# A change to a kernel

A Trainium2 kernel in raw Bass. Each change is traced through the code before it is run; then its result is given, and at the end why.

## The inputs

From the reference program:

~~~python
D_MODEL = 2048
BATCH = 1
SEQ = 256
DEPTH = 1
MIX_WIDTH = D_MODEL
MLA_WIDTH = D_MODEL // 2
HGRN_WIDTH = MIX_WIDTH - MLA_WIDTH
MLA_HEADS = 8
MLA_V_DIM = MLA_WIDTH // MLA_HEADS
MLA_NOPE_DIM = 128
MLA_ROPE_DIM = 64
MLA_Q_RANK = D_MODEL // 4
MLA_KV_RANK = D_MODEL // 8
ROPE_BASE = 10000.0
Q_BLOCK = 128
HGRN_HEADS = 8
HGRN_KEY_DIM = 128
HGRN_VAL_DIM = HGRN_WIDTH // HGRN_HEADS
HGRN_QK_WIDTH = HGRN_HEADS * HGRN_KEY_DIM
HGRN_CHUNK = 64
D_FF = 4 * D_MODEL
NORM_EPS = 1e-6
N_MOD = 6
IN_WIDTH = MLA_Q_RANK + MLA_KV_RANK + MLA_ROPE_DIM + 3 * HGRN_QK_WIDTH + 2 * HGRN_WIDTH
GRID_W = 64
WIN_R = 8
WIN_C = 16
ATTN_HEADS = 8
HEAD_DIM = 128
D_ATTN = ATTN_HEADS * HEAD_DIM
D_CONV = D_MODEL // 2
CONV_WIDTH = 31
CONV_PAD = CONV_WIDTH // 2
D_FF_2 = -(-8 * D_MODEL // (3 * 256)) * 256
EPS = 1e-6
IN_SPLITS = [D_ATTN, D_ATTN, D_ATTN, D_CONV, D_CONV, D_MODEL, D_MODEL]
N_IN = sum(IN_SPLITS)
_drawn_inputs = setup_inputs
def setup_inputs(seed=0):
    out = dict(first_inputs(seed))
    for name, value in second_inputs(seed + 1).items():
        if name != "x":
            out[name + "_2"] = value
    return out
def setup_inputs(seed=0):
    import zlib
    import numpy as np
    out = dict(_drawn_inputs(seed))
    spreads = {}
    factors = {'post_mix_g': 2.77,
     'pre_mlp_g': 2.831,
     'post_mlp_g': 2.819,
     'q_norm_g': 8.0,
     'kv_norm_g': 5.683,
     'hgrn_norm_g': 12.739,
     'hgrn_lb_logits_fwd': 3.093,
     'hgrn_lb_logits_bwd': 3.414,
     'rpb_2': 2.677,
     'conv_ln_b_2': 3.74,
     'b_dw_2': 2.782}
    for name, (base, spread) in spreads.items():
        noise = np.random.default_rng([zlib.crc32(name.encode()), seed]).standard_normal(out[name].shape)
        drawn = base * np.exp(spread * noise) if base else spread * noise
        out[name] = __import__('jax').numpy.asarray(drawn.astype(out[name].dtype))
    for name, factor in factors.items():
        out[name] = (out[name] * factor).astype(out[name].dtype)
    return out
~~~

## The kernel

This version passes the check below. Parts that the changes do not touch are left out, as marked.

~~~python
from contextlib import ExitStack
import numpy as np
import concourse.bass as bass
from concourse import mybir
F32 = mybir.dt.float32
F32R = mybir.dt.float32r
I32 = mybir.dt.int32
U8 = mybir.dt.uint8
ALU = mybir.AluOpType
ACT = mybir.ActivationFunctionType
AX = mybir.AxisListType
P = 128
T = 256
D = 2048
DT = D // P
HEADS = 8
KT = 4
CW = 256
NK = 2
NW = 512
SLOTS = 4
MW = 1024
# ... lines 23 to 31 left out
OPENING_GROUPS = 2 * DT // 8
# ... lines 33 to 39 left out
N_MOD = 6
# ... lines 41 to 48 left out
ROUND_TAPS = 10, 4, 17
# ... lines 50 to 61 left out
C_IDENT, C_FLIP, C_RT, C_WIN, C_FREQ, C_HEAD = 0, 128, 256, 320, 384, 385
C_STRIPS = C_HEAD + 2 * HEADS
C_COLS = C_STRIPS + 1
STRIP = 32
STRIPS = P // STRIP
# ... lines 67 to 101 left out
    def __init__(self, w, act, row_tile=0, row_tiles=DT, col0=0, width=CW, tiles=(0, P), out=None,
                 kind="plain", step=CW, tmp=None):
        self.w, self.act, self.row_tile, self.row_tiles = w, act, row_tile, row_tiles
        self.col0, self.width, self.tiles, self.out, self.kind = col0, width, tiles, out, kind
        self.step, self.tmp = step, tmp
        self.by_token = kind.startswith("tokens")
        depth = NK if self.by_token else KT
        self.chunks = [(k, min(depth, row_tiles - k)) for k in range(0, row_tiles, depth)]
class Phase:
    def __init__(self, name, iters, body, side=(), outer=False):
        self.name, self.iters, self.body, self.side = name, iters, body, list(side)
        self.chunks = [(b, k0, kn) for b, (lin, _, _) in enumerate(body) for k0, kn in lin.chunks]
        if outer:
            self.chunks.sort(key=lambda c: c[1])
        self.n_chunks = len(self.chunks)
        self.n_panels = len(body)
        self.slot_uses = [sum(j % SLOTS == s for j in range(self.n_chunks)) for s in range(SLOTS)]
# ... lines 119 to 122 left out
    for ph in phases:
        ph.piece0 = pieces
# ... lines 125 to 129 left out
    for ph in phases:
        ph.chunk0, ph.use0, ph.panel0, ph.extra0, ph.half0 = chunks, list(uses), panels, extras, halves
        ph.last_before = list(last)
        for s in range(SLOTS):
            uses[s] += ph.slot_uses[s] * ph.iters
        ph.n_extra = sum(EXTRA[lin.kind] for lin, _, _ in ph.body)
# ... lines 136 to 143 left out
def build(nc, d, out):
    ctx = ExitStack()
    with ctx:
        at = [-(-nc.sbuf_base // 32) * 32]
        SBUF_END = nc.sbuf_usable_end
        def place(name, shape, dt, offset=None):
            size = int(np.prod(shape[1:])) * {F32: 4, F32R: 4, I32: 4, U8: 1}[dt]
            size = -(-size // 32) * 32
            if offset is None:
                offset = at[0]
                at[0] += size
            assert offset + size <= SBUF_END, (name, offset, size)
            return nc.alloc_sbuf_tensor_at(name, shape, dt, offset=offset)
        def sem(name):
            return ctx.enter_context(nc.semaphore(name))
# ... lines 159 to 167 left out
        big = at[0]
# ... lines 169 to 173 left out
        ones = place("ones", [P, P], F32)
        silu_c = place("silu_c", [P, 2 * DT], F32)
        mods = place("mods", [P, N_MOD * DT], F32)
# ... lines 177 to 184 left out
        gate_col = place("gate_col", [P, DT], F32)
# ... lines 186 to 193 left out
        size_tile = T * 4
        ps = ctx.enter_context(nc.psum_tensor("ps", [P, 8, 512], F32))
        ident = consts[:, C_IDENT:C_IDENT + P]
# ... lines 197 to 200 left out
        mod_acc_2 = place("mod_acc_2", [P, 2, MW], F32, big + 48 * size_tile)
        mod_acc = place("mod_acc", [P, 2, MW], F32, big + 64 * size_tile)
# ... lines 203 to 223 left out
        ang = place("ang", [P, 3, T], F32, big + 90 * size_tile)
        pos_i = place("pos_i", [P, T], I32, big + 93 * size_tile)
# ... lines 226 to 231 stand in the diff
        xh_1 = place("xh_1", [P, 2, D], F32, big)
        row_1 = place("row_1", [P, D], F32, big + 16 * size_tile)
        ff_half = D_FF // 2 // P
        ff1 = place("ff1", [P, ff_half, 2, T], F32R, big)
        y_2 = place("y_2", [P, 2, D], F32, big + 2 * ff_half * size_tile)
        row_2 = place("row_2", [P, D], F32, big + (2 * ff_half + DT + 4) * size_tile)
# ... lines 238 to 248 left out
        y_3 = place("y_3", [P, 2, D], F32, big + 16 * size_tile)
        row_3 = place("row_3", [P, D], F32, big + 32 * size_tile)
# ... lines 251 to 254 left out
        y_4 = place("y_4", [P, 2, D], F32, acts_at)
        row_4 = place("row_4", [P, D], F32, big + 2 * (D_FF2 // P) * size_tile)
# ... lines 257 to 272 left out
        w_or = lin(d["w_out"][0], acts[:, HEADS:], row_tile=HEADS, row_tiles=HEADS, width=NW, step=NW,
                   kind="tokens_add")
# ... lines 275 to 315 left out
        landed = [sem(f"landed{s}") for s in range(SLOTS)]
# ... lines 317 to 323 left out
        row_out = sem("row_out")
        mod_landed = [sem(f"mod_landed{s}") for s in range(MOD_SLOTS)]
# ... lines 326 to 331 stand in the diff
        sigmoid_ready = sem("sigmoid_ready")
        def chunk_seq(ph, it, j):
            return ph.chunk0 + it * ph.n_chunks + j
        def freed(ph, it, j, first):
            if j >= SLOTS:
                return chunk_seq(ph, it, j - SLOTS) + 1
            if first:
                before = ph.last_before[j % SLOTS]
                return None if before is None else before + 1
            return chunk_seq(ph, it - 1, max(i for i in range(ph.n_chunks) if i % SLOTS == j % SLOTS)) + 1
        IDLE_BANK = 2 * ((by_name["w_or"].panel0 + 2) % 2)
# ... lines 343 to 348 left out
        def side_all(name):
            ph = by_name[name]
            return ph.piece0 + len(ph.side) * ph.iters
# ... lines 352 to 370 left out
        def column(name, i=0, n=1):
            return cols[:, COLUMN[name] + i:COLUMN[name] + i + n]
        def latent_gain(k):
            return column("q_norm_g", k) if k < 4 else column("kv_norm_g", k - 4)
        class Count:
            def __init__(self, sem_, base=0):
                self.sem, self.base = sem_, base
# ... lines 378 to 382 left out
        def count(name, steps):
            if name not in shared:
                shared[name] = [sem(name), 0]
            c = Count(*shared[name])
            shared[name][1] += steps
            return c
        class Split:
            def __init__(self, src, tiles, dst):
                self.src, self.tiles, self.dst = src, tiles, dst
                self.hi = count("split_hi", tiles // 2)
                self.lo = count("split_lo", tiles // 2)
        class Attention:
            def __init__(self, v, v_tok, prob, prob_t, dst, scale, bias=None, lag=1):
                self.dst = dst
                self.lag = lag
                self.v, self.v_tok, self.prob, self.prob_t = v, v_tok, prob, prob_t
                self.scale, self.bias = scale, bias
                self.v_turned = count("att_v_turned", UNITS)
                self.v_moved = count("att_v_moved", 4)
                self.scores = count("att_scores", UNITS)
                self.biased = count("att_biased", UNITS if bias is not None else 0)
                self.maxed = count("att_maxed", 2 * UNITS)
                self.exped = count("att_exped", UNITS)
                self.inverted = count("att_inverted", UNITS)
                self.normed = count("att_normed", UNITS)
                self.turned = count("att_turned", UNITS)
                self.moved = count("att_moved", UNITS)
                self.out = count("att_out", HEADS)
# ... lines 411 to 421 stand in the diff
                self.weighed = count("y_weighed", 5 if partial else 4)
                self.stat = count("y_stat", 6)
                self.added = count("x_added", 8)
                self.crossed = count("y_crossed", 8 if stream else 0)
                self.power = count("w_squared", 8 if stream else 0)
        class Turn:
            def __init__(self, xh, gain, shift=None, parked=None, halves=2):
                self.xh, self.gain, self.shift, self.parked = xh, gain, shift, parked
                self.squared = count("x_squared", 8 if halves == 1 else 0)
                self.stat = count("x_stat", 3 * halves)
                self.scaled = count("xh_scaled", 8)
                self.turned = count("xh_turned", DT)
                self.ring = count("h_ring", DT if shift else 0)
                self.hi = count("h_high", DT)
                self.lo = count("h_low", DT)
# ... lines 437 to 452 stand in the diff
        def weighed(o, half, b):
            cut = slice(b * NW, (b + 1) * NW)
            if o is o_1:
                return xh_1[:, half, cut]
            if o.partial and b == D // NW - 1:
                return o.row[:, half * NW:(half + 1) * NW]
            return o.y[:, half, cut]
        def weighed_at(o, b, half):
            ph = by_name["out_2"]
            if b < D // NW - 1:
# ... lines 463 to 472 left out
        c_sig, c_silu = map(sem, ("c_sig", "c_silu"))
        lb_diff, lb_sig, f_sig, lb_done, f_done, k_done, ksum_done, q_done = map(
            sem, ("lb_diff", "lb_sig", "f_sig", "lb_done", "f_done", "k_done", "ksum_done", "q_done"))
        diag_mm, diag_moved = map(sem, ("diag_mm", "diag_moved"))
# ... lines 477 to 479 left out
        ho_mm, ho_moved, ho_sq, ho_sum, hg_sig, hg_gate, h_out, h_hi, h_lo = map(
            sem, ("ho_mm", "ho_moved", "ho_sq", "ho_sum", "hg_sig", "hg_gate", "h_out", "h_hi", "h_lo"))
# ... lines 482 to 490 left out
        gate_ready, out_stored = map(sem, ("gate_ready", "out_stored"))
# ... lines 492 to 494 left out
        def _(sp):
# ... lines 496 to 526 left out
            def side(ph, it, n, section, r, i):
                slot = (ph.piece0 + n) % MOD_SLOTS
                if ph.piece0 + n >= MOD_SLOTS:
                    sp.wait_ge(side_products, piece_seq(ph, it, n) - (MOD_SLOTS - 1))
# ... lines 531 to 554 left out
            for g in range(8):
                half, quarter = divmod(g, 4)
                cut = slice(quarter * NW, (quarter + 1) * NW)
                sp.wait_ge(*o_4.added(g + 1))
                sp.dma_start(out[0, half * P:(half + 1) * P, cut], y_4[:, half, cut]).then_inc(out_stored, 16)
            sp.wait_ge(out_stored, 8 * 16)
        @block.gpsimd
        def _(pool):
# ... lines 563 to 565 left out
            pool.dma_start(pos_i[ROPE:P, :],
                           d["positions"][0:1, :].to_broadcast([ROPE, T])).then_inc(pos_landed, 16)
            ph = phases[0]
            for j in range(ph.n_chunks):
# ... lines 570 to 573 left out
                if j >= SLOTS:
                    pool.wait_ge(lo_ready, j - SLOTS + 1)
                pool.dma_start(wide[0][:, j % SLOTS, 0:kn, 0:lin_.width],
# ... lines 577 to 582 stand in the diff
            for k in range(DT):
                if k >= 4:
                    pool.wait_ge(*t_2.lo(k - 3))
# ... lines 586 to 591 stand in the diff
                for i in range(GRID_ROWS):
                    src = bass.AP(d["rpb_2"].tensor,
                                  (i - r + WIN_R - 1) * RPB_W + WIN_C - 1 - (GRID_W - 1),
# ... lines 595 to 600 left out
            pool.dma_start(row_3[:, :], d["mix_post_g_2"][0:1, :].to_broadcast([P, D])).then_inc(row_3_landed, 16)
            pool.wait_ge(extra, extra_all("gate_up"))
            pool.dma_start(row_4[:, :], d["ffn_post_g_2"][0:1, :].to_broadcast([P, D])).then_inc(row_4_landed, 16)
        @block.tensor
        def _(pe):
            def panel(ph, it, b, first):
# ... lines 607 to 611 left out
                for j in ids:
# ... lines 613 to 617 left out
                    for k in range(kn):
# ... lines 619 to 625 left out
                        for n, low in order:
                            c, bank = lin_.tiles[n], 2 * pair + n
                            if low:
                                mm = pe.matmul(ps[:, bank, 0:T], w_lo[:, slot, k, c:c + P], lin_.act[:, kk, 0, :],
                                               start=False, stop=at_last and n == 0, skip_group_check=True)
                            else:
                                mm = pe.matmul(ps[:, bank, :], w_hi[:, slot, k, c:c + P], lin_.act[:, kk, :, :],
                                               start=at_first, stop=at_last and n == 1, skip_group_check=True)
                    mm.then_inc(chunk_used, 1)
                    beside(ph, j, first)
            def token_chunk(ph, j, halves=(0, 1)):
# ... lines 637 to 641 left out
                for k in range(kn):
                    at_first, at_last = j == ids[0] and k == 0, j == ids[-1] and k == kn - 1
                    hi, lo = (wide[i][:, slot, k, 0:lin_.width] for i in (1, 2))
                    for half in halves:
# ... lines 646 to 649 left out
                        mm = pe.matmul(o, a_lo, hi, start=False, stop=at_last, skip_group_check=True)
                if halves[-1] == 1:
                    mm.then_inc(chunk_used, 1)
                elif j == ids[-1]:
                    mm.then_inc(last_of[ph.name].first_half.sem, 1)
            def token_panel(ph, b):
                lin_ = ph.body[b][0]
                seq = panel_seq(ph, 0, b)
                if ph.name == "in_v":
                    pe.wait_ge(mods_done, OPENING_GROUPS)
# ... lines 660 to 673 left out
            def turn(t, tiles):
                for k in tiles:
# ... lines 676 to 678 left out
                    for half in (range(2) if k >= 4 else (1,)):
                        c = k % 2 * T + half * P
                        mm = pe.transpose(ps[:, 4 + k // 2 % 4, c:c + P], t.xh[:, half, k * P:(k + 1) * P], ident)
                    mm.then_inc(t.turned.sem, 1)
            def turn_first(t):
# ... lines 684 to 694 stand in the diff
                "uq": lambda k: (lat_lo, 6), "up_0": t_2.lo, "in_c": t_3.lo, "gate_up": t_4.lo,
                "w_oa": att1.lo, "w_or": lambda k: (h_lo, -(-k // 4)), "att_o": att2.lo,
                "conv_o": lambda k: s_conv.lo(k // 2), "out_2": lambda k: s_merged.lo(k // 2),
                "down_0": relu_tiles("up_0"), "down_1": relu_tiles("up_1"),
# ... lines 699 to 701 left out
            def turn_values(tiles, done):
                for i in range(2 * HEADS):
                    half, h = divmod(i, HEADS)
                    pe.transpose(ps[:, 4 + i // 4, (i % 4) * P:(i % 4 + 1) * P],
                                 tiles[:, h, half * P:(half + 1) * P], ident).then_inc(done.sem, 1)
            def attention_step(a, scores, u):
                def pv(h):
# ... lines 709 to 711 left out
                    for s in range(2):
                        mm = pe.matmul(ps[:, 7, 0:T], a.v_tok[:, s, h, :], a.prob_t[:, h % 2, s, :],
                                       start=s == 0, stop=s == 1)
                    mm.then_inc(a.out.sem, 1)
# ... lines 716 to 720 left out
                if 0 <= v < UNITS:
# ... lines 722 to 724 left out
                    for s in range(2):
                        mm = pe.transpose(ps[:, 6, s * P:(s + 1) * P],
                                          a.prob[:, v % 2, s * P:(s + 1) * P], ident)
                    mm.then_inc(a.turned.sem, 1)
# ... lines 729 to 738 left out
            def beside(ph, j, first):
# ... lines 740 to 742 left out
                if ph.name == "in_f":
# ... lines 744 to 748 left out
                        turn_values(att1.v, att1.v_turned)
                    if j == 11:
# ... lines 751 to 775 stand in the diff
                    pe.wait_ge(summed, summed_all("in_v2"))
                if ph.name == "in_g" and j % 3 == 2 and (j + 1) // 3 < ATT_STEPS:
# ... lines 778 to 780 left out
                if ph.name == "att_o" and 1 <= j <= 4:
                    for k in (2 * j - 2, 2 * j - 1):
                        pe.wait_ge(ln_sq, k + 1)
                        pe.matmul(ps[:, 5, 0:T], ones[:, :], ring[:, k % 4, :], start=k == 0,
                                  stop=k == HEADS - 1).then_inc(ln_mm, 1)
            def turn_vectors(tiles):
                for t in tiles:
# ... lines 788 to 799 stand in the diff
                              skip_group_check=True)
            def scale_piece(block, p):
# ... lines 802 to 807 left out
                for k in range(rows):
                    turn, strip = divmod(rows * p + k, STRIPS)
                    c = DT + rows * p + k
                    mm = pe.matmul(ps[strip * STRIP:(strip + 1) * STRIP, 6, 0:w],
# ... lines 812 to 814 left out
                mm.then_inc(scale_used, 1)
            def block_columns(block):
# ... lines 817 to 825 left out
                for i in range(tiles):
                    mm = pe.matmul(ps[:, 7, i:i + 1], scale_rows[:, i * P:(i + 1) * P],
                                   consts[:, C_STRIPS:C_STRIPS + 1], start=False, stop=True, skip_group_check=True)
                if block == BLOCKS - 1:
                    mm.then_inc(mod_mm, OPENING_GROUPS)
                else:
                    mm.then_inc(opening_mm, 1)
            def turn_x(half):
                for quarter in range(4):
# ... lines 835 to 837 left out
                    for i in range(4):
                        k = 4 * quarter + i
                        mm = pe.transpose(ps[:, quarter, i * P:(i + 1) * P],
                                          t_1.xh[:, half, k * P:(k + 1) * P], ident)
                    mm.then_inc(t_1.turned.sem, 2)
# ... lines 843 to 879 left out
            def turn_latent():
                pe.wait_ge(summed, 3)
                pe.wait_ge(lat_scaled, 4)
                for k in range(7):
                    for half in range(2):
                        src = q_tok[:, half, k * P:(k + 1) * P] if k < 4 else \
                            kv_tok[:, half, (0, P, P + ROPE)[k - 4]:(P, 2 * P, 2 * P + ROPE)[k - 4]]
                        mm = pe.transpose(ps[:, k % 4, k // 4 * T + half * P:k // 4 * T + (half + 1) * P], src, ident)
                mm.then_inc(lat_turned, 1)
# ... lines 889 to 902 left out
            def diagonal():
                pe.wait_ge(summed, summed_all("in_f"))
                pe.wait_ge(mods_done, 8)
                pe.wait_ge(ksum_done, 1)
                for h in range(HEADS):
                    for half in range(2):
                        i = 2 * h + half
                        cut = slice(half * P, (half + 1) * P)
                        pe.matmul(ps[:, 4 + i // 4, (i % 4) * P:(i % 4 + 1) * P], qb[:, h, cut],
# ... lines 912 to 917 stand in the diff
                    pe.wait_ge(q_done, 2)
                if 4 <= g < 4 + N_STEPS:
# ... lines 920 to 928 left out
            def level_step(step):
# ... lines 930 to 934 left out
                for i in range(2 * HEADS):
# ... lines 936 to 938 left out
                    mm = pe.matmul(o, kk[:, h, half * P:(half + 1) * P], q_[:, :, 1 - way, :],
                                   start=True, stop=True)
                mm.then_inc(level_mm, 1)
# ... lines 942 to 950 left out
            def outputs():
                pe.wait_ge(off_moved, 4)
                for h in range(HEADS):
                    for t in range(2):
                        o = ps[:, 4 + h // 2, (h % 2) * T + t * P:(h % 2) * T + (t + 1) * P]
                        pe.matmul(o, hv_tok[:, t, h, :], a_diag[:, h, t, :], start=True, stop=False)
                        mm = pe.matmul(o, hv_tok[:, 1 - t, h, :], a_off[:, 1 - t, h, :], start=False, stop=True)
                    mm.then_inc(ho_mm, 1)
            def sum_heads():
                for h in range(HEADS):
# ... lines 961 to 964 left out
                    mm = pe.matmul(ps[0:HEADS, 4, 0:T], sel, kf[:, h, :], start=h == 0, stop=h == HEADS - 1)
                mm.then_inc(ho_sum, 1)
            def spread_heads():
                pe.wait_ge(*ho_stat(3))
                pe.wait_ge(ho_moved, 4)
                for h in range(HEADS):
                    mm = pe.matmul(ps[:, 4 + h // 2, (h % 2) * T:(h % 2 + 1) * T],
                                   consts[0:HEADS, C_IDENT + h:C_IDENT + h + 1].to_broadcast([HEADS, P]),
                                   rstd_h, start=True, stop=True)
# ... lines 974 to 984 stand in the diff
                pe.wait_ge(summed, summed_all("down_1") - 1)
                keep_warm(2 * ((by_name["down_1"].panel0 + 2) % 2), 2)
                turn_first(t_3)
                keep_warm(2 * ((by_name["down_1"].panel0 + 2) % 2), 8)
# ... lines 989 to 996 left out
            def before_att_o():
                pe.wait_ge(conv_step, TAPS * HEADS)
                pe.wait_ge(*att2.lo(HEADS))
                for k in range(HEADS):
                    mm = pe.matmul(ps[:, 4, 0:T], ones[:, :], zc[:, k, :], start=k == 0, stop=k == HEADS - 1)
                mm.then_inc(ln_mm, 1)
# ... lines 1003 to 1026 left out
        def _(act):
# ... lines 1028 to 1109 left out
            def weighed_square(o, b, half, after=None):
                last = b == D // NW - 1
                act.wait_ge(*o.squared(after if after is not None else 2 * b + 4 if o.partial else 2 * b + 3 + half))
# ... lines 1113 to 1136 left out
            def latent_high():
                act.wait_ge(lat_turned, 1)
                for k in LATENT_ORDER:
                    src = ps[:, k % 4, k // 4 * T:(k // 4 + 1) * T]
                    if k == 6:
# ... lines 1142 to 1151 stand in the diff
                    yield i, half, slice(quarter * NW, (quarter + 1) * NW)
            def turn_norm(t):
# ... lines 1154 to 1188 left out
            def turn_high(t, tiles):
                for k in tiles:
                    src = ps[:, 4 + k // 2 % 4, k % 2 * T:(k % 2 + 1) * T]
                    act.wait_ge(*t.turned((k | 1) + 1))
                    if t.shift is not None:
                        tile, c0 = t.shift
                        if k == 0:
                            act.wait_ge(mods_done, 10)
# ... lines 1197 to 1199 left out
                    else:
                        act.activation(acts[:, k, 0, :], src, ACT.Identity,
                                       scale=t.gain[:, k:k + 1]).then_inc(t.hi.sem, 1)
# ... lines 1203 to 1205 left out
            def split_tiles(s, first, end):
                for k in range(first, end, 2):
                    act.copy(s.dst[:, k:k + 2, 0, :], s.src[:, k:k + 2, :]).then_inc(s.hi.sem, 1)
            def move_values(tok, turned, moved):
                flat = tok.rearrange("p s h d -> p (s h d)")
                for i in range(4):
                    act.wait_ge(*turned(4 * i + 4))
                    act.copy(flat[:, i * 512:(i + 1) * 512], ps[:, 4 + i, :]).then_inc(moved.sem, 1)
            def attention_step(a, u):
                if u < UNITS:
                    act.wait_ge(*a.maxed(2 * u + 2))
                    if u >= 2:
                        act.wait_ge(*a.turned(u - 1))
# ... lines 1219 to 1222 left out
                if 2 <= u < UNITS + 2:
                    v = u - 2
                    h, half = divmod(v, 2)
                    act.wait_ge(*a.turned(v + 1))
# ... lines 1227 to 1230 left out
                if u >= 4 and u % 2 == 0 and (u - 4) // 2 < HEADS:
                    h = (u - 4) // 2
                    act.wait_ge(*a.out(h + 1))
                    act.copy(a.dst[:, h, 0, :], ps[:, 7, 0:T]).then_inc(a.hi.sem, 1)
            def beside(ph, it, j, first):
# ... lines 1236 to 1240 left out
                if ph.name == "in_f":
                    if j == 12:
                        move_values(att1.v_tok[:], att1.v_turned, att1.v_moved)
# ... lines 1244 to 1258 stand in the diff
                    weighed_square(o, 2, 1, 6)
                if ph.name == "in_g" and j % 3 == 2 and (j - 2) // 3 < ATT_STEPS:
                    attention_step(att2, (j - 2) // 3)
                if ph.name == "att_o":
# ... lines 1263 to 1272 left out
                    if j in (12, 13):
                        for k in range(4 * j - 48, 4 * j - 44):
                            act.wait_ge(ln_norm, k + 1)
                            act.activation(cb[:, k, :], zc[:, k, :], ACT.Sigmoid,
                                           bias=column("conv_ln_b_2", k)).then_inc(ln_sig, 1)
# ... lines 1278 to 1291 left out
            def start():
                move_vectors([0])
                act.wait_ge(cols_moved, 1)
                act.activation(silu_c[:, 0:DT], column("c", 0, DT), ACT.Sigmoid).then_inc(c_sig, 1)
# ... lines 1296 to 1298 left out
                for half in range(2):
                    for quarter in range(4):
                        act.wait_ge(*t_1.turned(8 * half + 2 * quarter + 2))
# ... lines 1302 to 1418 left out
        def _(dve):
            count = [0]
            def link(ins):
                ins.then_inc(dve_chain, 1)
                count[0] += 1
                dve.wait_ge(dve_chain, count[0])
# ... lines 1425 to 1436 left out
            def beside(ph, it, j, first):
# ... lines 1438 to 1442 left out
                if ph.name == "in_f":
                    if 4 <= j < 9:
# ... lines 1445 to 1460 stand in the diff
                if ph.name == "in_v2" and j % 2 == 1:
                    bias_step((j - 1) // 2)
# ... lines 1463 to 1470 left out
                if ph.name in ("in_qk", "in_v2", "in_g"):
                    round_ = ("in_qk", "in_v2", "in_g").index(ph.name)
                    taps, before = ROUND_TAPS[round_], sum(ROUND_TAPS[:round_])
# ... lines 1474 to 1478 left out
            def modulation(ph, it, first, n, section, r, i):
# ... lines 1480 to 1482 left out
                acc = (mod_acc_2 if section == 2 else mod_acc)[:, i, :]
# ... lines 1484 to 1486 left out
                else:
                    dve.wait_ge(side_products, piece_seq(ph, it, n) - 1)
                    ins = dve.scalar_tensor_tensor(acc, mod_w[:, slot, :], c, acc, ALU.mult, ALU.add)
                ins.then_inc(side_products, 1)
            def convolution(tile, n, done):
                tap = (PAD, *range(PAD), *range(PAD + 1, TAPS))[n]
                shift = tap - PAD
                to, end = max(0, -shift), min(T, T - shift)
# ... lines 1495 to 1660 left out
            def turn_low(o, t, before, ph):
                for k in range(DT + 2):
# ... lines 1663 to 1667 left out
                    if k >= 2:
                        n = k - 2
                        src = ps[:, 4 + n // 2 % 4, n % 2 * T:(n % 2 + 1) * T]
                        if t.shift is not None:
                            dve.wait_ge(*t.ring(n + 1))
                            less = ring[:, n % 4, :]
                        dve.wait_ge(*t.hi((n | 1) + 1))
                        if t.shift is None:
                            less = acts[:, n, 0, :].bitcast(F32)
# ... lines 1677 to 1680 left out
            def boundary(o, t, before, ph):
# ... lines 1682 to 1694 left out
                if o.partial:
                    weigh_last(o, before, 1)
                dve.wait_ge(*o.squared(8))
                half_root(y_sums, y_root, o.stat, 1)
                if not o.partial:
                    weigh_last(o, before, 1)
# ... lines 1701 to 1703 left out
                residual(o, before, x_tok, 1, [0])
                half_inverse(x_root, t.stat, 1)
# ... lines 1706 to 1712 stand in the diff
            def finish(o, ph):
                for half in range(2):
# ... lines 1715 to 1738 left out
            def scale_gain(name, scale):
                dve.scalar_tensor_tensor(gains[:, :], mods[:, scale * DT:(scale + 1) * DT], 1.0,
                                         column(name, 0, DT), ALU.add, ALU.mult).then_inc(gains_ready, 1)
                dve.wait_ge(gains_ready, BLOCKS + 1)
            def gate_gain(name, gate):
                dve.tensor_tensor(gate_col[:, :], mods[:, gate * DT:(gate + 1) * DT],
                                  column(name, 0, DT), ALU.mult).then_inc(gate_ready, 1)
# ... lines 1746 to 1750 left out
            def attention_step(a, u):
                if u < UNITS:
                    dve.wait_ge(*a.scores(u + 1))
                    src = ps[:, 4 + u % 2, 0:T]
                    if a.bias is not None:
                        if u >= 2:
                            dve.wait_ge(*a.turned(u - 1))
# ... lines 1758 to 1788 left out
            def layer_norm_step(j):
# ... lines 1790 to 1803 left out
                if 10 <= j <= 11:
                    for k in range(4 * j - 40, 4 * j - 36):
                        dve.scalar_tensor_tensor(zc[:, k, :], zc[:, k, :], column("conv_ln_g_2", k), rstd[:, :],
                                                 ALU.mult, ALU.mult).then_inc(ln_norm, 1)
                if j in (13, 14):
                    for k in range(4 * j - 52, 4 * j - 48):
                        dve.wait_ge(ln_sig, k + 1)
                        dve.wait_ge(ln_norm, k + 1)
                        dve.scalar_tensor_tensor(zc[:, k, :], zc[:, k, :], column("conv_ln_b_2", k), cb[:, k, :],
                                                 ALU.add, ALU.mult).then_inc(ln_norm, 1)
# ... lines 1814 to 1825 stand in the diff
                dve.wait_ge(c_sig, 1)
                dve.tensor_tensor(silu_c[:, DT:2 * DT], silu_c[:, 0:DT], column("c", 0, DT),
# ... lines 1828 to 1855 left out
            def shift_piece(block, p):
# ... lines 1857 to 1860 left out
                acc = mod_acc[:, 0, block % 2 * NW:block % 2 * NW + width]
# ... lines 1862 to 1872 left out
            def take_block(block):
# ... lines 1874 to 1876 left out
                if last:
                    dve.wait_ge(mod_mm, OPENING_GROUPS)
# ... lines 1879 to 1881 left out
                                       column("b_mod", DT + t0, tiles), ALU.add))
                moved = dve.tensor_tensor(mods[:, k], ps[:, 7, 4:4 + tiles], column("b_mod", t0, tiles), ALU.add)
                if last:
                    moved.then_inc(mods_done, OPENING_GROUPS)
                    dve.wait_ge(mods_done, OPENING_GROUPS)
# ... lines 1887 to 1889 left out
                dve.scalar_tensor_tensor(gains[:, k], mods[:, DT + t0:DT + t0 + tiles], 1.0,
                                         column("pre_mix_g", t0, tiles), ALU.add, ALU.mult).then_inc(gains_ready, 1)
# ... lines 1892 to 1907 left out
            def forget_step(j):
# ... lines 1909 to 1924 left out
                if j == 44:
                    dve.wait_ge(k_done, 2)
# ... lines 1927 to 1932 stand in the diff
                    dve.tensor_tensor(hq[:, :, :], hq[:, :, :], hf[:, :, :], ALU.mult).then_inc(q_done, 1)
                    dve.wait_ge(q_done, 2)
# ... lines 1935 to 1940 left out
                if g == 26:
                    dve.wait_ge(ho_sum, 1)
# ... lines 1943 to 1945 left out
                if g == 29:
                    dve.wait_ge(hg_gate, 1)
                    for i in range(2):
                        heads, banks = slice(4 * i, 4 * i + 4), slice(4 + 2 * i, 6 + 2 * i)
                        dve.wait_ge(ho_sum, 2 + i)
                        dve.scalar_tensor_tensor(qb[:, heads, :], qb[:, heads, :], column("hgrn_norm_g"),
                                                 ps[:, banks, :].rearrange("p b (h t) -> p (b h) t", t=T),
                                                 ALU.mult, ALU.mult).then_inc(h_out, 1)
                        dve.wait_ge(h_out, 2 * i + 1)
                        dve.tensor_tensor(qb[:, heads, :], qb[:, heads, :], hg[:, heads, :],
                                          ALU.mult).then_inc(h_out, 1)
                        dve.wait_ge(h_out, 2 * i + 2)
# ... lines 1958 to 2079 left out
    before = None
    for ph, after in zip(phases, [*phases[1:], None]):
# ... lines 2082 to 2086 left out
        before = (ph, ph.iters - 1, last, ph.iters == 1)
# ... lines 2088 to 2121 left out
~~~

## The check

Each version is built for the chip and then run in the instruction-level simulator with its race detector on. The run must end, and the outputs must be finite and agree with the reference within bounds. A version can fail by a data race, a semaphore race, a deadlock, NaN or inf, wrong values, a read of memory that it has not written, or a refusal by the build. The simulator fills memory that was never written with NaN and refuses most reads of bytes that still belong to an earlier tile. The race detector takes semaphore waits and drains, with what follows from them, as order. Queue order serves between TensorE's matmuls and transposes, except in the row-tile case below; on another engine it does not order a compute instruction's write after an earlier compute instruction's read, whatever the distance. It also counts as data races, when nothing orders them, two engines on one PSUM bank and 32-partition quadrant, reads included; two matmuls from different row tiles of one tiling mode into one bank and quadrant; and two Pool instructions in which different Q7 cores both read or both write the same 16 partitions, the cores being counted from each operand's start partition. A wait on an engine's compute instruction covers its earlier compute instructions. Most reads of SBUF or PSUM bytes last written under another tensor's name are refused, padding included.

## Change 1, to the kernel above

~~~diff
--- before.py
+++ after.py
@@ -226,6 +226,7 @@
         prob1 = place("prob1", [P, 2, T], F32, big + 88 * size_tile)
         prob1_t = place("prob1_t", [P, 2, 2, T], F32, big + 90 * size_tile)
         rot = place("rot", [P, 2, T], F32, big + 94 * size_tile)
+        mod_rows = place("mod_rows", [P, NW], F32, big + 94 * size_tile)
         hg = place("hg", [P, HEADS, T], F32, big + 88 * size_tile)
         kr = ring[:, 2, :]
         y_1 = place("y_1", [P, 2, D], F32, acts_at)
@@ -326,6 +327,9 @@
         more_landed = [sem(f"more_landed{s}") for s in range(MOD_SLOTS)]
         side_products = sem("side_products")
         mod_mm = sem("mod_mm")
+        rows_summed, rows_kept = sem("rows_summed"), sem("rows_kept")
+        gate_stored, row_1_landed, row_2_landed = map(sem, ("gate_stored", "row_1_landed", "row_2_landed"))
+        gate_row = nc.dram_tensor("gate_row", (2, D), F32, kind="Internal").ap()
         opening_mm, opening_mods = sem("opening_mm"), sem("opening_mods")
         mods_done = sem("mods_done")
         extra = sem("extra")
@@ -411,11 +415,9 @@
                 self.hi = count("att_hi", HEADS)
                 self.lo = count("att_lo", HEADS)
         class Tokens:
-            def __init__(self, y, row, gain=None, partial=False, row_landed=None, stream=True):
-                self.y, self.row, self.gain, self.partial, self.stream = y, row, gain, partial, stream
-                self.row_mm = count("row_mm", 1 if row_landed is None else 0)
-                self.row_moved = count("row_moved", 4 if row_landed is None else 0)
-                self.row_ready = self.row_moved(4) if row_landed is None else (row_landed, 16)
+            def __init__(self, y, row, row_landed, partial=False, stream=True):
+                self.y, self.row, self.partial, self.stream = y, row, partial, stream
+                self.row_ready = (row_landed, 16)
                 self.first_half = count("first_half", 1)
                 self.half_added = count("y_half_added", 1 if partial else 0)
                 self.squared = count("y_squared", 8)
@@ -437,16 +439,16 @@
         row_3_landed, row_4_landed = sem("row_3_landed"), sem("row_4_landed")
         t_1 = Turn(xh_0, gains, (mods, 0), x_turned, 1)
         att1 = Attention(kv1[:, :, 1, :], v1_tok, prob1, prob1_t, att_out, MLA_SCALE, lag=2)
-        o_1 = Tokens(y_1, row_1, gate_col, True)
+        o_1 = Tokens(y_1, row_1, row_1_landed, True)
         t_2 = Turn(xh_1, gains, (mods, 3 * DT))
-        o_2 = Tokens(y_2, row_2, gate_col, True)
+        o_2 = Tokens(y_2, row_2, row_2_landed, True)
         t_3 = Turn(y_2, column("mix_pre_g_2", 0, DT))
         att2 = Attention(None, v2_tok, prob2, prob2_t, heads_2, NA_SCALE, bias, lag=2)
         s_conv = Split(zc, HEADS, acts[:, HEADS:2 * HEADS])
         s_merged = Split(gate2, DT, acts)
-        o_3 = Tokens(y_3, row_3, row_landed=row_3_landed)
+        o_3 = Tokens(y_3, row_3, row_3_landed)
         t_4 = Turn(y_3, column("ffn_pre_g_2", 0, DT))
-        o_4 = Tokens(y_4, row_4, row_landed=row_4_landed, stream=False)
+        o_4 = Tokens(y_4, row_4, row_4_landed, stream=False)
         last_of = {"w_or": o_1, "down_1": o_2, "out_2": o_3, "down_2": o_4}
         by_tokens = {"w_oa": o_1, "w_or": o_1, "down_0": o_2, "down_1": o_2, "out_2": o_3, "down_2": o_4}
         ADDED = (0, 0), (1, 0), (0, 1), (1, 1), (0, 2), (1, 2), (0, 3), (1, 3)
@@ -577,6 +579,14 @@
                                lin_.w[k0 * P:(k0 + kn) * P,
                                       p0 * lin_.step + lin_.col0:p0 * lin_.step + lin_.col0 + lin_.width]
                                .rearrange("(k p) n -> p k n", p=P)).then_inc(first_landed[j % SLOTS], 16)
+            def gate_to_row(n, row, landed):
+                pool.wait_ge(gate_ready, n + 1)
+                pool.dma_start(gate_row[n, :].rearrange("(k p) -> p k", p=P), gate_col[:, :], allow_slow_non_contiguous=True).then_inc(gate_stored, 16)
+                pool.wait_ge(gate_stored, 16 * (n + 1))
+                if n == 0:
+                    pool.wait_ge(ho_sum, 1)
+                pool.dma_start(row[:, :], gate_row[n:n + 1, :].to_broadcast([P, D])).then_inc(landed, 16)
+            gate_to_row(0, row_1, row_1_landed)
             tile, c0 = t_2.shift
             pool.wait_ge(mods_done, 10)
             pool.wait_ge(*o_1.power(8))
@@ -586,6 +596,7 @@
                 pool.wait_ge(*t_2.hi(k + 1))
                 pool.tensor_scalar(ring[:, k % 4, :], acts[:, k, 0, :].bitcast(F32), tile[:, c0 + k:c0 + k + 1], None,
                                    ALU.subtract).then_inc(t_2.ring.sem, 1)
+            gate_to_row(1, row_2, row_2_landed)
             pool.wait_ge(summed, summed_all("down_1"))
             pool.wait_ge(*t_3.turned(DT))
             for r in range(GRID_ROWS):
@@ -684,11 +695,6 @@
                 for k in range(4):
                     pe.wait_ge(*t.scaled(1))
                     pe.transpose(ps[:, 4 + k // 2 % 4, k % 2 * T:k % 2 * T + P], t.xh[:, 0, k * P:(k + 1) * P], ident)
-            def spread_row(o):
-                for k in range(DT):
-                    mm = pe.matmul(ps[:, 4 + k // 4, (k % 4) * P:(k % 4 + 1) * P],
-                                   o.gain[:, k:k + 1].to_broadcast([P, P]), ident, start=True, stop=True)
-                mm.then_inc(o.row_mm.sem, 1)
             def relu_tiles(name):
                 return lambda k: (extra, by_name[name].extra0 + 3 * (k // 2))
             ready = {
@@ -751,25 +757,26 @@
                         pe.wait_ge(*att1.v_moved(4))
                     if 11 <= j < 11 + ATT_STEPS:
                         attention_step(att1, scores_1, j - 11)
-                    if j in (31, 32):
+                    if j == 31:
                         pe.wait_ge(*att1.lo(HEADS))
                         pe.wait_ge(side_products, ph.piece0 + 17)
-                        sum_mods(mod_acc_2, [j - 31], 5)
+                        sum_rows(mod_acc_2)
+                    if j == 34:
+                        turn_rows(1, 5)
                     if j == 47:
                         pe.wait_ge(side_products, side_all("in_f"))
-                        sum_mods(mod_acc, [0, 1])
+                        sum_rows(mod_acc)
                 if ph.name in ("in_hg", "w_oa"):
                     hgrn_step(j if ph.name == "in_hg" else by_name["in_hg"].n_chunks + j)
-                if ph.name == "w_or" and j == 3:
-                    pe.wait_ge(gate_ready, 1)
-                    pe.wait_ge(h_out, 2)
-                    spread_row(o_1)
-                if ph.name == "down_0" and j in (1, 2):
+                if ph.name == "w_or" and j == 11:
+                    pe.wait_ge(h_out, 4)
+                    pe.wait_ge(side_products, side_all("w_or"))
+                    sum_rows(mod_acc)
+                if ph.name == "down_0" and j == 1:
                     pe.wait_ge(side_products, side_all("up_0"))
-                    sum_mods(mod_acc, [j - 1])
-                if ph.name == "down_0" and j == 10:
-                    pe.wait_ge(gate_ready, 2)
-                    spread_row(o_2)
+                    sum_rows(mod_acc)
+                if ph.name == "down_0" and j == 3:
+                    turn_rows(4, 5)
                 if ph.name == "in_v2" and j % 2 == 1 and j < 13:
                     bias_step((j + 3) // 2)
                 if ph.name == "in_g" and j == 8:
@@ -788,12 +795,17 @@
                     rows = min(P, N_COLUMNS - t * P)
                     pe.transpose(ps[:, 4 + t // 4, (t % 4) * P:(t % 4) * P + rows], v_rows[0:rows, t, :],
                                  consts[0:rows, C_IDENT:C_IDENT + rows]).then_inc(cols_turned, 1)
-            def sum_mods(acc, groups, bank=4):
-                for g in groups:
-                    for i in range(8):
-                        mm = pe.matmul(ps[:, bank, 8 * g + i:8 * g + i + 1], acc[:, g, i * P:(i + 1) * P],
-                                       ones[:, 0:1], start=True, stop=True)
-                    mm.then_inc(mod_mm, 1)
+            def sum_rows(acc):
+                sums = acc[:].rearrange("p g n -> p (g n)")
+                for i in range(STRIPS):
+                    mm = pe.matmul(ps[i * STRIP:(i + 1) * STRIP, 4, :], ones[:, 0:STRIP],
+                                   sums[:, i * NW:(i + 1) * NW], start=True, stop=True)
+                mm.then_inc(rows_summed, 1)
+            def turn_rows(n, bank):
+                pe.wait_ge(rows_kept, n)
+                for i in range(NW // P):
+                    mm = pe.transpose(ps[:, bank, i * P:(i + 1) * P], mod_rows[:, i * P:(i + 1) * P], ident)
+                mm.then_inc(mod_mm, 2)
             def keep_warm(bank, n):
                 for _ in range(n):
                     pe.matmul(ps[:, bank, 128:384], ident, consts[:, C_IDENT:C_IDENT + 2 * P], start=True, stop=True,
@@ -912,6 +924,8 @@
                                   hq[:, h, cut], start=True, stop=True).then_inc(diag_mm, 1)
             def hgrn_step(g):
                 if g == 1:
+                    turn_rows(2, 5)
+                if g == 2:
                     diagonal()
                 if g == 4:
                     pe.wait_ge(diag_moved, 4)
@@ -974,11 +988,11 @@
                     if h % 4 == 3:
                         mm.then_inc(ho_sum, 1)
             def before_up_0():
-                pe.wait_ge(side_products, side_all("w_or"))
                 pe.wait_ge(summed, summed_all("w_or") - 1)
-                sum_mods(mod_acc, [0, 1], IDLE_BANK)
+                turn_rows(3, IDLE_BANK)
+                keep_warm(IDLE_BANK + 1, 2)
                 turn_first(t_2)
-                keep_warm(IDLE_BANK + 1, 6)
+                keep_warm(IDLE_BANK + 1, 8)
                 turn(t_2, range(8))
                 pe.wait_ge(mods_done, 10)
             def before_in_c():
@@ -1142,10 +1156,10 @@
                         act.copy(kr[ROPE:P, :], src[ROPE:P]).then_inc(kr_moved, 1)
                     else:
                         act.activation(lat[:, k, 0, :], src, ACT.Identity, scale=latent_gain(k)).then_inc(lat_hi, 1)
-            def keep_row(o):
-                for i in range(4):
-                    act.wait_ge(*o.row_mm(1))
-                    act.copy(o.row[:, i * NW:(i + 1) * NW], ps[:, 4 + i, :]).then_inc(o.row_moved.sem, 1)
+            def keep_rows(n):
+                act.wait_ge(rows_summed, n)
+                act.wait_ge(mod_mm, OPENING_GROUPS + 2 * (n - 1))
+                act.copy(mod_rows[:, :], ps[:, 4, :]).then_inc(rows_kept, 1)
             def pieces():
                 for i in range(8):
                     quarter, half = divmod(i, 2)
@@ -1244,15 +1258,19 @@
                     if 14 <= j < 14 + ATT_STEPS:
                         attention_step(att1, j - 14)
                     forget_step(j)
+                    if j == 36:
+                        keep_rows(1)
+                if ph.name == "in_hg" and j == 0:
+                    keep_rows(2)
                 if ph.name in ("in_hg", "w_oa"):
                     hgrn_step(j if ph.name == "in_hg" else by_name["in_hg"].n_chunks + j)
                 if ph.name == "w_or":
-                    if j == 6:
-                        keep_row(o_1)
                     if j == 12:
                         load_root()
-                if ph.name == "down_0" and j == 16:
-                    keep_row(o_2)
+                    if j == 15:
+                        keep_rows(3)
+                if ph.name == "down_0" and j == 5:
+                    keep_rows(4)
                 if (ph.name, j) in (("down_1", 57), ("out_2", 28)):
                     o = by_tokens[ph.name]
                     weighed_square(o, 2, 0, 6)
@@ -1445,16 +1463,15 @@
                         rope(j - 4)
                     if 14 <= j < 14 + ATT_STEPS:
                         attention_step(att1, j - 14)
-                    if j == 36:
-                        take_mods(2, 4, 5)
+                    if j == 38:
+                        take_mods(4, 5)
                         gate_gain("post_mix_g", 2)
                     forget_step(j)
-                if ph.name == "in_hg" and j == 0:
-                    take_mods(2, 6)
                 if ph.name == "down_1" and j == 56:
                     weighing(o_2, 2)
                 if ph.name == "down_0" and j == 7:
-                    take_mods(2, 10)
+                    take_mods(10, 5)
+                    dve.wait_ge(gate_stored, 16)
                     gate_gain("post_mlp_g", 5)
                 if ph.name in ("in_hg", "w_oa"):
                     hgrn_step(j if ph.name == "in_hg" else by_name["in_hg"].n_chunks + j)
@@ -1706,7 +1723,7 @@
                 residual(o, before, x_tok, 0, [1])
                 residual(o, before, x_tok, 1, [1])
                 if ph.name == "up_0":
-                    take_mods(2, 8, IDLE_BANK)
+                    take_mods(8, IDLE_BANK)
                     scale_gain("pre_mlp_g", 4)
                 remainder(ph, 0, 0)
                 turn_low(o, t, before, ph)
@@ -1814,12 +1831,14 @@
                 if j == 15:
                     dve.wait_ge(ln_norm, 2 * HEADS)
                     split_tiles(s_conv, 0, 4)
-            def take_mods(groups, before, bank=4):
-                dve.wait_ge(mod_mm, before + groups)
+            def take_mods(before, bank):
+                dve.wait_ge(mod_mm, before + 2)
                 at_ = 8 * before
-                dve.tensor_tensor(mods[:, at_:at_ + 8 * groups], ps[:, bank, 0:8 * groups],
-                                  column("b_mod", at_, 8 * groups), ALU.add).then_inc(mods_done, groups)
-                dve.wait_ge(mods_done, before + groups)
+                turned = ps[:, bank, :].rearrange("p (i j s) -> p j i s", j=STRIPS, s=STRIP)[:, :, :, 0]
+                to, less = (c.rearrange("p (j i) -> p j i", j=STRIPS)
+                            for c in (mods[:, at_:at_ + DT], column("b_mod", at_, DT)))
+                dve.tensor_tensor(to, turned, less, ALU.add).then_inc(mods_done, 2)
+                dve.wait_ge(mods_done, before + 2)
             def start():
                 dve.memset(spare[:, :], 1.0).then_inc(const_set, 1)
                 dve.memset(ones[:, :], 1.0).then_inc(const_set, 1)
@@ -1927,6 +1946,7 @@
                     dve.tensor_tensor(qb[:, :, :], kf[:, :, :], kb[:, :, :], ALU.add).then_inc(ksum_done, 1)
             def hgrn_step(g):
                 if g == 4:
+                    take_mods(6, 5)
                     dve.wait_ge(diag_mm, 16)
                     dve.tensor_tensor(qb[:, :, :], hq[:, :, :], hb[:, :, :], ALU.mult).then_inc(q_done, 1)
                     dve.wait_ge(q_done, 1)
~~~

### Trace

1. Hunks in order.
- `mod_rows` [P,512] F32 at big+94 tiles, under `rot` and the end of `hg`.
- New semaphores `rows_summed`, `rows_kept`, `gate_stored`, `row_1_landed`, `row_2_landed`; DRAM `gate_row` (2, D).
- `Tokens` loses `row_mm`/`row_moved`; o_1..o_4 now take a landed semaphore.
- Pool: `gate_to_row(0)` and `gate_to_row(1)` store `gate_col` and broadcast it into `row_1`/`row_2`.
- PE: `spread_row` and `sum_mods` go; `sum_rows` (bank 4) and `turn_rows` (bank 5 or IDLE_BANK) come. `diagonal` moves from g 1 to g 2.
- ACT: `keep_row` goes; `keep_rows(1..4)` copies bank 4 to `mod_rows`.
- DVE: `take_mods(before, bank)` moves to in_f j 38, hgrn g 4, up_0 boundary and down_0 j 7; it also waits on `gate_stored`.

2. Values. `sum_rows` strip i computes `ones[:, 0:STRIP]`.T @ sums[:, 512i:512i+512]: 32 equal rows, one bank wide. Outputs start at 0, 32, 64, 96, distinct column tiles and quadrants, so `start=True` in one does not clear another's bits; the Trainium skill's PSUM page puts the zero region at bank × quadrants written. `turn_rows` puts mod_rows[m, 128i+p] at column 128i+m of partition p. `take_mods` picks i, j, s=0: column 128i+32j, hence sum 512j+128i+p. Destination `(j i)` is tile 4j+i, which covers 512j+128i. First tile 0, middle j=2,i=1 → 9, last 15. `at_` = 32, 48, 64, 80; 80+16 = 96 = N_MOD*DT. The values match.

3. Counts. OPENING_GROUPS = 2*16//8 = 4. `turn_rows` adds 2 each: 6, 8, 10, 12. `take_mods` waits before+2 = 6, 8, 10, 12 and raises `mods_done` to the same. `keep_rows(n)` waits 4, 6, 8, 10, so the previous transpose has finished reading `mod_rows` before the copy. The next `sum_rows` is behind PE's `rows_kept` wait, so bank 4 is free of the earlier ACT read.

4. Is the first round able to stall? PE sums at j 31, ACT copies at j 36, PE transposes at j 34, DVE takes at j 38. ACT at 36 needs slot use 32, and DVE at 38 needs use 34. `mm.then_inc(chunk_used, 1)` stands before `beside(ph, j, first)`, so both are already posted while PE waits inside j 34. In down_0 the same shape holds: PE 1, ACT 5, PE 3, DVE 7; four slots cover both. No cycle in either.

5. Around in_hg: PE g 1 waits `rows_kept` 2, from ACT j 0, which needs only the sum at in_f j 47. PE g 2 then waits `mods_done` 8 in `diagonal`, while DVE raises it at g 4. DVE reaches g 4 with in_hg chunk 0 used, already true. It also needs ACT's share of chunk 4, so ACT must not wait on `diag_mm` at g below 4. ACT's hgrn steps are left out. DVE's own `diag_mm` wait is at g 4, after `take_mods(6, 5)`, so that line makes no cycle. No printed line closes a loop.

6. PSUM banks here. `diagonal` writes banks 4 to 7. Bank 4's ACT read is behind `rows_kept` 2, bank 5's DVE read behind `mods_done` 8. `turn_rows(2, 5)` overwrites the bank 5 that DVE read at in_f j 38; the later chunks' low parts come from DVE, and PE has consumed them by in_hg g 1. At j 31 `att1.lo(HEADS)` closes the attention's use of banks 4 and 5.

7. `mod_acc` reuse: the old `take_mods(2, 6)` at in_hg j 0 made DVE wait for PE's reads. Now DVE has no such direct wait until g 4. Could a side product overwrite `mod_acc` first? ACT's `keep_rows(2)` at j 0 waits `rows_summed` 2, and work that DVE takes from ACT after it inherits that. From j 4, reuse of in_hg chunk 0's slot also follows the sum on PE. The exposure is a first-row product at j 0 or just after. Which phase starts that section, and any wait beside its first row, are left out. This stays a possible fault, not a shown one.

8. `mod_rows` bytes: 512*4 = 2048 bytes, tiles 94 and 95. `rot`'s users are in_f j 4 to 8 on DVE, before the attention's low parts that PE awaits at j 31. `hg` covers tiles 88 to 95, so heads 6 and 7 share the bytes. They come from in_hg's last panel, behind PE panels issued after the g 1 transposes; a wait on that panel covers the reads. `hg`'s last printed read precedes `h_out` 4, which PE awaits at w_or j 11 before summing; ACT copies after `rows_summed` 3. Each copy writes all 128 rows and 512 columns under the name read. Closed.

9. w_or round: w_or has 8/2 = 4 chunks per panel and 4 panels, 16 chunks. PE at j 11 waits for all w_or side products. If the last one falls at j 15, DVE needs chunk 11 used, posted before the wait. ACT's copy at j 15 follows its share of chunk 15, so DVE is not cut off, assuming `beside` comes after that share; the line is omitted. Bank 4 had `spread_heads` output, whose DVE reads end by `h_out` 4. `turn_rows(3, IDLE_BANK)` keeps the old `summed` wait; `keep_warm` uses the neighbouring bank. `turn_first` writes bank 4 only after `rows_kept` 3. DVE's up_0 take waits 10, then PE waits `mods_done` 10.

10. Gate path: `gate_ready` n+1 precedes the store, and `wait_ge(gate_stored, 16 * (n + 1))` precedes the DRAM read. The DMA page says queue placement does not order such a pair and a full-count wait does; the wait is there. DVE waits `gate_stored` 16 before rewriting `gate_col`. The second store starts only after DVE's second `gate_ready`, so its increments cannot satisfy that wait early. The layout `(k p) -> p k` matches `gate_col`'s tiles. Slow element descriptors: 16 per partition, 2048 in all, far below a limit that concerns HWDGE anyway.

11. Row destinations. `row_1` is tiles 16 to 23, written once `ho_sum` is 1, meaning PE has finished reading `kf` in `sum_heads`. Which older tensor lies there is left out. `row_2` is tiles 84 to 91, clear of ff1 (0 to 63), y_2 (64 to 79) and mod_rows (94, 95). Its load follows `gate_ready` 2 at down_0 j 7, against the old copy at j 16; reads use `row_ready`, now (landed, 16). The line where weighing awaits it is omitted, but the attribute is kept for all four objects.

12. Pool order: `gate_to_row(0)` needs DVE in_f j 38 and PE's head sums, neither needing later Pool work. `gate_to_row(1)` needs DVE down_0 j 7, whose gate wait is met by store 0. The rpb loads come after. No cycle.

13. Weighing: arithmetic, counts, slot distances and PSUM ownership close. The riskiest new access is `mod_rows` under `hg`, closed by PE's `rows_kept` wait at g 1 and by `h_out` 4 before the third sum. Remaining doubt, in order: the `mod_acc` overwrite near in_hg j 0, the tenant under `row_1`, and ACT's hidden hgrn steps against the g 4 take. None is established, so a pass is forecast, with a data race as the main alternative.

Verdict before the run: it passes the check (chance of passing: 72 in 100).

### Result

The version failed with a data race.

~~~text
RaceCondition: Single-core race (core 0)
WRITE(mod_acc_81) without proper synchronization with prior op READ(mod_acc_81) which is PE instruction #1621, but this WRITE is only synchronized with PE instructions through #1620.
Prior Instruction I-4046 :  PE Matmult wait:S[side_products]>=64 out=[dt.float32@ps_set+2048:[[4096, 32], [1, 512]]] in=[dt.float32@mod_acc_81_set:[[2048, 128], [1, 512]], dt.float32@ones_58_set:[[128, 128], [1, 32]]] start_tensor_calc=True stop_tensor_calc=True tile_size=(128, 32) tile_position=(0, 0) 
Current Instruction I-16412 : DVE TensorScalarPtr wait:S[mod_landed0]>=400 out=[dt.float32@mod_acc_81_set:[[2048, 128], [1, 1024]]] in=[dt.float32@mod_w_82_set:[[4096, 128], [1, 1024]], dt.float32@silu_c_59_set+16:[[32, 128], [1, 1]]] op0=AluOpType.mult reverse0=False op1=AluOpType.bypass reverse1=False apply_transpose=False is_tensor_scalar_addr=False is_scalar_tensor_tensor=False is_tensor_tensor_scan=False negate_second_output=False  update:S[side_products]++1
~~~

## Trying a fix

Step 7 found it. DVE I-16412 starts a section over `mod_acc` (`silu_c` offset 16 = DT) while PE's I-4046, #1621, the first `sum_rows` matmul after side product 64, may still read. The repair needs `rows_summed` 2, where `take_mods(2, 6)` waited.

~~~diff
--- before.py
+++ after.py
@@ -1468,4 +1468,6 @@
                         gate_gain("post_mix_g", 2)
                     forget_step(j)
+                if ph.name == "in_hg" and j == 0:
+                    dve.wait_ge(rows_summed, 2)
                 if ph.name == "down_1" and j == 56:
                     weighing(o_2, 2)
~~~

`rows_summed` reaches 2 on the last strip of that sum, so DVE's later products follow all four reads. The wait stands where the removed take stood, and PE's sum needs only earlier work, so no new cycle arises. The third increment follows the second on PE. The later rounds keep their takes before reuse. The tenant under `row_1` and hidden ACT steps could still bring a second fault. Chance of passing: 85 in 100.

The patched version passed the check.

The run confirms that the wait on `rows_summed` orders the reuse of `mod_acc`, and neither doubt of the forecast brought a second fault under the check; the patched version was not run on a chip. The patch cures the fault. It gives up only DVE running past the sum at in_hg j 0; the take at g 4 and the rest of the change stay. Which phase starts the section after side product 64, and where DVE issues its products relative to `beside`, stand in left-out lines. That the wait comes before those products rests on the place of the removed take and on the passing run.

## Why change 1 failed

The deciding rule, that an overwrite must be ordered after another engine's read, comes from the check; the Trainium skill's architecture page calls such unsynchronised access a real hazard. Before the change, the `mod_mm` count in DVE's take at in_hg j 0 stood behind the sum's reads. The change moves that take to g 4, and the message shows DVE's write synchronized only through PE #1620, one instruction short of the first read. The new increment is on the sum's last matmul, and the TensorE page says matmuls complete in program order, so one wait covers all strips. On a chip a late PE could sum overwritten values (not run).

The trace in hindsight. Step 13 ranked the exposure that step 7 had found first among its doubts and still set it aside with "None is established", although the removed wait was the only printed one tying DVE to this read before g 4. It also called `mod_rows` under `hg` the riskiest new access, when the access left open was the reuse of `mod_acc`.

Step 7 itself softened the suspicion with "work that DVE takes from ACT after it inherits that", naming no DVE wait on such work. Its slot-reuse argument begins only at j 4 and leaves the earlier products open.

Printed code pointed to the race. `modulation` writes `mod_acc` for sections other than 2, w_or sums `mod_acc` again, and `side_products` tells PE that products are done but never tells DVE that PE has read them. The `chunk_used` increment comes before the sum, as step 4 itself noted.

The doubt about the tenant under `row_1` concerns lines that the patched version keeps; it passed the check with them. The same holds for the ACT doubt at g 4.

To carry over. When a change delays or moves a consumer whose wait also guarded an accumulator's reuse, find the accumulator's next writer, on whichever engine, and check that it is ordered after the reader's last instruction, by a wait of its own or by what follows from other waits or drains. A slot-release increment posted before those reads does not cover them.
